# A change to a kernel

A Trainium2 kernel in raw Bass. Each change is traced through the code before it is run; then its result is given, and at the end why.

## The inputs

From the reference program:

~~~python
D_MODEL = 1024
BATCH = 1
SEQ = 1024
DEPTH = 2
GRID_W = 64
CTX_LEN = 256
HEAD_DIM = 64
ROPE_THETA = 10000.0
EPS = 1e-6
ATTN_SCALE = HEAD_DIM ** -0.5
Q_BLOCK = 128
ATT_WIDTH = D_MODEL // 2
ATT_HEADS = ATT_WIDTH // HEAD_DIM
ATT_KV_HEADS = ATT_HEADS // 4
ATT_GROUP = ATT_HEADS // ATT_KV_HEADS
ATT_KV_WIDTH = ATT_KV_HEADS * HEAD_DIM
POOL_WINDOWS = (2, 4, 8, 16)
POOL_WIDTH = D_MODEL // 4
POOL_GROUP_DIM = POOL_WIDTH // len(POOL_WINDOWS)
NA_WIDTH = D_MODEL // 4
NA_HEADS = NA_WIDTH // HEAD_DIM
NA_KH_MAX = 8
NA_KW = 16
MIX_WIDTH = ATT_WIDTH + POOL_WIDTH + NA_WIDTH
IN_SPLITS = (ATT_WIDTH, ATT_KV_WIDTH, ATT_KV_WIDTH, ATT_WIDTH,
             POOL_WIDTH, POOL_WIDTH,
             NA_WIDTH, NA_WIDTH, NA_WIDTH, NA_WIDTH)
IN_OFFSETS = tuple(int(o) for o in np.cumsum((0,) + IN_SPLITS))
IN_WIDTH = IN_OFFSETS[-1]
SPLIT_POINTS = IN_OFFSETS[1:-1]
DEPTH_2 = 1
CHUNK = 64
PLE_DIM = 256
FOX_HEADS = 8
FOX_HEAD_DIM = 64
RWKV_HEADS = 8
DECAY_LORA = 64
def setup_inputs(seed=0):
    out = dict(first_inputs(seed))
    for name, value in second_inputs(seed + 1).items():
        if name != "x":
            out[name + "_2"] = value
    return out
def setup_inputs(seed=0):
    import zlib
    import numpy as np
    out = dict(_drawn_inputs(seed))
    spreads = {}
    factors = {'att_q_gain': 8.0,
     'att_k_gain': 8.0,
     'pool_scale': 3.705,
     'na_q_gain': 8.0,
     'na_k_gain': 8.0,
     'na_rpb': 8.0,
     'k_k_2': 3.84,
     'gn_g_2': 4.255,
     'gn_b_2': 22.029,
     'g_ple_2': 200.0,
     'g_ffn_2': 3.304,
     'conv_b_2': 3.218,
     'p_2': 8.0,
     'w_ple_gate_2': 8.0,
     'w_ple_up_2': 8.0}
    for name, (base, spread) in spreads.items():
        noise = np.random.default_rng([zlib.crc32(name.encode()), seed]).standard_normal(out[name].shape)
        drawn = base * np.exp(spread * noise) if base else spread * noise
        out[name] = __import__('jax').numpy.asarray(drawn.astype(out[name].dtype))
    for name, factor in factors.items():
        out[name] = (out[name] * factor).astype(out[name].dtype)
    return out
~~~

## The kernel

This version passes the check below. Parts that the changes do not touch are left out, as marked.

~~~python
from contextlib import ExitStack
import concourse.bass as bass
import numpy as np
from concourse import mybir
ACT = mybir.ActivationFunctionType
ALU = mybir.AluOpType
AX_X = mybir.AxisListType.X
F32 = mybir.dt.float32
F32R = mybir.dt.float32r
P = 128
D = 1024
KD = D // P
SEQ = 1024
CTX = 256
TOK = SEQ + CTX
HD = 64
GRID_W = 64
ROWS = SEQ // GRID_W
DEPTH = 2
BANK = 512
# ... lines 21 to 25 left out
NA_HEADS = 4
NA_SLOTS = 16
RPB_ROW = 2 * GRID_W - 1
CHUNK = 64
# ... lines 30 to 32 left out
FOX_TILES = 4
C_LOW = 32
R_TILES = 4
R_ALL = 3 * R_TILES + 2
R_HEADS = 2 * R_TILES
N_CHUNKS = SEQ // CHUNK
LEVELS = 6
GN_EPS = 64e-5
DECAY_RATE = float(np.exp(-0.5))
def constants():
    ident = np.eye(P, dtype=np.float32)
# ... lines 44 to 50 left out
    half = 16
    freq = (np.float32(10000.0) ** (-np.arange(half, dtype=np.float32) / np.float32(half))).astype(np.float32)
    t = np.arange(SEQ)
    pos = np.where((np.arange(P) % 64 < 32)[:, None], (t // GRID_W)[None], (t % GRID_W)[None]).astype(np.float32)
    ang = (pos * freq[np.arange(P) % 16][:, None]).astype(np.float32)
    inv = np.zeros((P, 2, TOK), np.float32)
    for tile in range(2):
        for h in range(2):
            w = 2 ** (2 * tile + h + 1)
            for base, n in ((0, SEQ), (SEQ, CTX)):
                i = np.arange(n)
                cnt = np.minimum(i + w // 2 - 1, n - 1) - np.maximum(i - w // 2, 0) + 1
                inv[h * 64:(h + 1) * 64, tile, base:base + n] = (1.0 / cnt)[None]
    c = np.arange(GRID_W)
    c0 = np.clip(c - 8, 0, GRID_W - 16)
# ... lines 66 to 81 stand in the diff
        minus_row[part:part + heads] = np.kron(-np.eye(heads), np.ones((1, P)))
    pick = np.zeros((P, NORM_TILES, 2 * NORM_TILES), np.float32)
    spread = np.zeros((2 * NORM_TILES, NORM_TILES, P), np.float32)
    for tile in range(NORM_TILES):
        for h in range(2):
            pick[h * HD:(h + 1) * HD, tile, 2 * tile + h] = 1.0 / HD
            spread[2 * tile + h, tile, h * HD:(h + 1) * HD] = 1.0
    running = np.ones((P, SEQ), np.float32)
    running[:, ::CHUNK] = 0.0
    return {
        "c_minus_row": minus_row, "c_running": running, "c_pick": pick, "c_spread": spread,
# ... lines 93 to 99 stand in the diff
        self.eng, self.sem, self.n = eng, sem, 0
    def done(self, ins):
        self.n = self.n + 1
        ins.then_inc(self.sem, 1)
        self.eng.wait_ge(self.sem, self.n)
class Program:
    def __init__(self, nc, ins, out, stack):
        self.nc, self.ins, self.out, self.stack = nc, ins, out, stack
        self.acc = stack.enter_context(nc.psum_tensor("acc", [P, 2, 3 * BANK], F32))
        self.aux = stack.enter_context(nc.psum_tensor("aux", [P, 2, BANK], F32))
        self.names = 0
        self.semaphores = []
    def sbuf(self, st, name, shape, dtype=F32, side="left"):
        self.names += 1
        return st.enter_context(self.nc.sbuf_tensor(f"{name}_{self.names}", shape, dtype, side=side))
    def pair(self, st, name, shape, side="left"):
        return (self.sbuf(st, name + "_hi", shape, F32R, side), self.sbuf(st, name + "_lo", shape, F32R, side))
    def sem(self, name):
        self.names += 1
        self.semaphores.append(self.nc.alloc_semaphore(f"{name}_{self.names}"))
        return self.semaphores[-1]
# ... lines 121 to 126 left out
def load(pg, pairs):
    loaded = pg.sem("operands_loaded")
    with pg.nc.Block() as block:
        @block.sync
        def _(sp):
            for dst, src in pairs:
                sp.dma_start(dst, src).then_inc(loaded, 16)
            sp.wait_ge(loaded, 16 * len(pairs))
# ... lines 135 to 141 left out
        self.loaded = [pg.sem("weights_loaded") for _ in range(2)]
        self.rounded, self.parted = pg.sem("weights_rounded"), pg.sem("weights_parted")
        self.first_rounded = pg.sem("first_weights_rounded")
        self.half = nk // 2
        self.half_loaded, self.half_parted = pg.sem("half_loaded"), pg.sem("half_parted")
def stream_weights(sp, tile_of, w, n):
    first = tile_of(0, 0)
    sp.dma_start(w.raw[:, 0, :w.half], first[:, :w.half]).then_inc(w.half_loaded, 16)
    sp.dma_start(w.raw[:, 0, w.half:], first[:, w.half:]).then_inc(w.loaded[0], 16)
# ... lines 151 to 162 left out
    for j, (b, ks, loaded, parted) in enumerate(pieces):
# ... lines 164 to 178 left out
def multiply(nc, pe, w, rhs, acc, chunks, nk, acc_ready, acc_free, n, turns=1):
    hi, lo = rhs
    def product(b, c0, cn, k):
        out, cols, kr = acc[:, b, c0:c0 + cn], slice(c0, c0 + cn), k + b * (turns - 1) * nk
# ... lines 183 to 192 left out
        for c0, cn in chunks:
# ... lines 194 to 207 left out
MAIN = [(0, BANK), (BANK, BANK)]
# ... lines 209 to 211 left out
def gemm_store(pg, w_of, n, rhs, z, chunks, nk=KD, func=None, loads=()):
# ... lines 213 to 216 left out
        acc_ready, acc_free, loaded = pg.sem("acc_ready"), pg.sem("acc_free"), pg.sem("operands_loaded")
# ... lines 218 to 242 left out
def gemm_gate(pg, w_of, n, rhs, y, y0, chunks, func=ACT.Silu):
# ... lines 244 to 277 left out
def gemm_residual(pg, w_of, n, rhs, x, parts, nk, store=None):
# ... lines 279 to 314 left out
def feature_norm(pg, cn, x, h, width, parts, x_dram=None, loads=()):
    nc = pg.nc
    chunks = [c for c in BOTH if c[0] < width]
    with ExitStack() as st:
        sq = pg.sbuf(st, "squares", [P, 2, width])
        total = pg.sbuf(st, "squares_sum", [P, width])
        n_tiles = width // P
# ... lines 322 to 331 left out
        operands = pg.sem("operands_loaded")
# ... lines 333 to 382 left out
                nc.vector.scalar_tensor_tensor(diag[:], cn["ident"][:].unsqueeze(1).to_broadcast([P, n_tiles, P]), float(D),
                                               rstd[:].unsqueeze(2).to_broadcast([P, n_tiles, P]), ALU.mult, ALU.mult).then_inc(diag_ready, 1)
# ... lines 385 to 416 left out
def part_tiles(pg, tiles, dst, loads=()):
# ... lines 418 to 420 left out
    loaded = pg.sem("operands_loaded")
# ... lines 422 to 439 left out
def head_norm(pg, cn, jobs, width, rope):
    nc, I = pg.nc, pg.ins
    chunks = [c for c in BOTH if c[0] < width]
    n = len(jobs)
    heads = 2 * n
    with ExitStack() as st:
# ... lines 446 to 449 left out
        if rope:
            turned, level = pg.sbuf(st, "turned", [P, SEQ]), pg.sbuf(st, "level", [P, SEQ])
        loaded, sq_ready, sq_used = pg.sem("operands_loaded"), pg.sem("squares_ready"), pg.sem("squares_used")
        rms_ready, inverted, spread_ready, normed = pg.sem("rms_ready"), pg.sem("inverted"), pg.sem("spread_ready"), pg.sem("normed")
        rot_ready, rot_used, level_ready, done = pg.sem("rot_ready"), pg.sem("rot_used"), pg.sem("level_ready"), pg.sem("done")
# ... lines 455 to 542 left out
                    mm = nc.tensor.transpose(pg.aux[:, g % 2, j * P:(j + 1) * P], tile, cn["ident"][:])
# ... lines 544 to 550 left out
    def __init__(self, q, maxima, blocks, v, k=None, keys=None, bias=None):
        self.q, self.k, self.keys, self.maxima, self.blocks, self.v, self.bias = q, k, keys, maxima, blocks, v, bias
def pair_attention(pg, cn, pairs, q_cols, totals, ring, beside=None, mask=None):
# ... lines 554 to 557 left out
    exps, blocks, first_exp = [], [], []
    for p, pair in enumerate(pairs):
        first_exp.append(len(exps))
        for q0, qn, tiles in pair.blocks:
# ... lines 562 to 575 left out
    at = 2 * len(exps)
    for b in reversed(range(len(blocks))):
        first, last, p, q0, qn = blocks[b]
        at = min(at - 1, 2 * first - 3)
# ... lines 580 to 588 left out
    order = [task for at in sorted(tasks) if at < 0 for task in tasks[at]]
# ... lines 590 to 623 left out
        inverse = pg.sbuf(st, "inverse", [P, BANK])
# ... lines 625 to 633 left out
        halves = (slice(0, HD), slice(HD, P))
# ... lines 635 to 865 left out
    for g, (u0, count, dst) in enumerate(groups):
# ... lines 867 to 874 left out
        sums = pg.sbuf(st, "sums", [P, 2])
        inv_sums = pg.sbuf(st, "inv_sums", [P, 2])
        turns, value = [pg.aux[:, 0, :]] + [pg.acc[:, b, 2 * BANK:] for b in range(2)], pg.aux[:, 1, :]
# ... lines 878 to 880 left out
        out_ready, out_copied, own = pg.sem("out_ready"), pg.sem("out_copied"), pg.sem("dve_step")
# ... lines 882 to 985 left out
        self.pg, self.cn, self.l, self.mod, self.gains = pg, cn, l, mod, (gain_x, gain_c)
# ... lines 987 to 991 left out
        self.rows = pg.sbuf(st, "rows", [2, self.n * P])
        self.bias = pg.sbuf(st, "bias", [P, self.n])
        self.gain = pg.sbuf(st, "gain", [P, KD])
        self.loaded = [pg.sem("weights_loaded") for _ in range(2)]
        self.small, self.acc_ready, self.copied = pg.sem("small_loaded"), pg.sem("acc_ready"), pg.sem("row_copied")
        self.cond_ready, self.turned, self.own = pg.sem("cond_ready"), pg.sem("turned"), pg.sem("dve_step")
# ... lines 998 to 1000 left out
        tiles = self.pg.ins["w_mod"][self.l, g * self.wide:(g + 1) * self.wide].rearrange("t p k n -> p t k n")
# ... lines 1002 to 1006 left out
        nc, I, l = self.pg.nc, self.pg.ins, self.l
# ... lines 1008 to 1032 left out
            mm = nc.tensor.transpose(self.pg.aux[:, 0, 2 * m:2 * m + 2], self.rows[:, m * P:(m + 1) * P], self.cn["ident"][0:2, 0:2])
# ... lines 1034 to 1036 left out
        step = Counter(dve, self.own)
# ... lines 1038 to 1064 left out
def pooling(pg, l, z, out, parts, modulation_in):
    nc, I = pg.nc, pg.ins
    width = TOK if len(parts) == 2 else SEQ
    chunks = BOTH if len(parts) == 2 else MAIN
    with ExitStack() as st:
        inv = pg.sbuf(st, "inv_count", [P, 2, TOK])
# ... lines 1071 to 1073 left out
        loaded, own, cleared = pg.sem("operands_loaded"), pg.sem("dve_step"), pg.sem("weights_cleared")
        pooled, mixed = pg.sem("pooled"), pg.sem("mixed")
        m = modulation_in(st)
        with nc.Block() as block:
# ... lines 1078 to 1095 left out
            def _(dve):
# ... lines 1097 to 1100 left out
                for s0, n in parts:
# ... lines 1102 to 1104 left out
                    for tile in range(2):
# ... lines 1106 to 1120 left out
                        done = nc.vector.tensor_tensor(z[:, tile, s0:s0 + n], mid, z[:, tile, s0:s0 + n], ALU.subtract)
# ... lines 1122 to 1141 left out
    nc, I = pg.nc, pg.ins
# ... lines 1143 to 1149 left out
        cleared, loaded, own = pg.sem("cleared"), pg.sem("masks_loaded"), pg.sem("dve_step")
# ... lines 1151 to 1194 left out
    nc, I = pg.nc, pg.ins
# ... lines 1196 to 1224 left out
def mixers(pg, cn, l, feats, st, next_modulation):
    nc, I = pg.nc, pg.ins
# ... lines 1227 to 1231 left out
    with ExitStack() as att:
        kv_heads, n_tiles = 2, TOK // P
# ... lines 1234 to 1248 left out
        by_head = lambda t: mix[:, t, 0:2 * BANK].rearrange("p (h n) -> p h n", h=2)
        def query_pair(p):
            kv = p // 2
            maxima = [[(c0, min(428, TOK - c0), []) for c0 in range(0, TOK, 428)] for qb in range(SEQ // P)] + [[(SEQ, CTX, [])] for qb in range(q_ctx)]
            blocks = [(q0, BANK, [(t, 0, False) for t in range(n_tiles)]) for q0, _ in MAIN]
# ... lines 1254 to 1257 left out
        pair_attention(pg, cn, [query_pair(p) for p in range(4)], SEQ + q_ctx * P, [by_head(5), total[:]], 4, by_head(4))
# ... lines 1259 to 1267 left out
    with ExitStack() as na:
# ... lines 1269 to 1280 left out
        inner = pg.sbuf(na, "bias_inner", [P, NA_HEADS, 10, GRID_W])
        na_bias(pg, l, table, inner)
        units, groups = [], []
        for h in range(NA_HEADS):
            lo, kt = h % 2 * HD, 2 + h // 2
            for qb in range(SEQ // P + q_ctx):
                q = z[lo:lo + HD, h // 2, qb * P:(qb + 1) * P]
                v_of = lambda t: v_tok[:, t, h * HD:(h + 1) * HD]
                k_of = lambda c0, cw: z[lo:lo + HD, kt, c0:c0 + cw]
# ... lines 1290 to 1477 left out
def forget_sums(pg, cn, h, c_parts, minus_c):
    nc, I = pg.nc, pg.ins
    n = FOX_TILES * 2
    with ExitStack() as st:
# ... lines 1482 to 1487 left out
        loaded, made, act_step, own = pg.sem("operands_loaded"), pg.sem("logits_made"), pg.sem("act_step"), pg.sem("dve_step")
# ... lines 1489 to 1504 left out
                    mm = nc.tensor.transpose(pg.aux[:, 0, t * n:(t + 1) * n], c_sum[:, t * P:(t + 1) * P], cn["ident"][0:n, 0:n])
# ... lines 1506 to 1535 left out
def forgetting_attention(pg, cn, h, yT):
    nc, I = pg.nc, pg.ins
    n_heads, n_tiles = FOX_TILES * 2, SEQ // P
    with ExitStack() as st:
# ... lines 1540 to 1552 left out
        with ExitStack() as prep:
            gains = pg.sbuf(prep, "gains", [P, 2])
            rows, masks = pg.sbuf(prep, "minus_row", [P, n_heads * P]), pg.sbuf(prep, "causal", [P, 2, P])
# ... lines 1556 to 1564 left out
        def forgetting_pair(p):
# ... lines 1566 to 1575 left out
            blocks = [(q0, BANK, [(t, max(0, t * P - q0), t * P >= q0) for t in range((q0 + BANK) // P)]) for q0, _ in MAIN]
            return Pair(q[:, p, :], maxima, blocks, lambda t, hh: v_tok[:, t, (2 * p + hh) * HD:(2 * p + hh + 1) * HD], k=k[:, p, :],
                        bias=lambda t, hh: minus_c[:, t, 2 * p + hh:2 * p + hh + 1])
        pair_attention(pg, cn, [forgetting_pair(p) for p in range(FOX_TILES)], SEQ,
                       [k[:, 0, :].rearrange("p (h n) -> p h n", h=2), total[:]], 3, mask=causal[:, 1, :])
def round_operands(pg, pairs):
    done = pg.sem("rounded")
# ... lines 1583 to 1588 left out
def rwkv_prepare(pg, cn, z, cols, a_in, b_in, bonus, end_decay):
    nc, I = pg.nc, pg.ins
    with ExitStack() as st:
        lora = pg.sbuf(st, "lora", [P, R_TILES * P])
        running = pg.sbuf(st, "running", [P, SEQ])
        total, before, inv, cur, prev, kk, sq, rk = (
            pg.sbuf(st, k, [P, SEQ]) for k in ("total", "before", "inv_decay", "decay", "prev_decay", "kk", "sq", "r_k"))
        sigs, rates = pg.sbuf(st, "sig", [P, 2, SEQ]), pg.sbuf(st, "rate", [P, 2, SEQ])
        loaded, turned = pg.sem("operands_loaded"), pg.sem("tanh_done")
# ... lines 1598 to 1601 left out
        own = pg.sem("dve_step")
        with nc.Block() as block:
# ... lines 1604 to 1609 left out
            def _(act):
# ... lines 1611 to 1622 left out
                for p in range(R_TILES):
# ... lines 1624 to 1626 left out
                    nc.scalar.activation(sq[:], flat(pg.aux[:]), ACT.Sqrt, scale=float(HD)).then_inc(krms_ready, 1)
# ... lines 1628 to 1632 left out
                    nc.scalar.activation(inv[:], total[:], ACT.Exp, scale=DECAY_RATE).then_inc(decay_ready, 1)
                    nc.scalar.activation(prev[:], before[:], ACT.Exp, scale=-DECAY_RATE).then_inc(decay_ready, 1)
# ... lines 1635 to 1637 left out
            def _(pe):
                pe.wait_ge(loaded, 48)
                pe.wait_ge(turned, 2)
                def low_rank(p):
                    for part, lo, used in ((0, 0, sig_ready), (1, HD, rate_ready)):
                        if p >= 1:
                            pe.wait_ge(used, p)
# ... lines 1645 to 1664 left out
            def _(dve):
                step = Counter(dve, own)
                tt, stt = nc.vector.tensor_tensor, nc.vector.scalar_tensor_tensor
                dve.wait_ge(loaded, 48)
                for p in range(R_TILES):
# ... lines 1670 to 1678 left out
                    nc.vector.tensor_tensor_scan(total[:], running[:], sig, 0.0, ALU.mult, ALU.add).then_inc(total_ready, 1)
                    dve.wait_ge(total_ready, 2 * p + 1)
                    tt(before[:], total[:], sig, ALU.subtract).then_inc(total_ready, 1)
# ... lines 1682 to 1689 left out
                    tt(kk[:], kk[:], sq[:], ALU.mult).then_inc(kk_scaled, 1)
# ... lines 1691 to 1695 left out
                    stt(bonus[:, p, :], flat(pg.aux[:]), float(HD), v, ALU.mult, ALU.mult).then_inc(tile_done, 1)
                dve.wait_ge(tile_done, R_TILES)
            @block.gpsimd
            def _(pool):
                for p in range(R_TILES):
# ... lines 1701 to 1703 left out
                    pool.wait_ge(decay_ready, 3 * p + 3)
                    nc.gpsimd.tensor_tensor(b_in[:, p, :], kk[:], rates[:, p % 2], ALU.mult).then_inc(scaled, 1)
                    nc.gpsimd.tensor_tensor(k, k, inv[:], ALU.mult).then_inc(scaled, 1)
                    pool.wait_ge(scaled, 4 * p + 2)
                    nc.gpsimd.tensor_tensor(b_in[:, p, :], b_in[:, p, :], inv[:], ALU.mult).then_inc(scaled, 1)
                    nc.gpsimd.tensor_tensor(r, r, cur[:], ALU.mult).then_inc(scaled, 1)
# ... lines 1710 to 1723 stand in the diff
        if t + 1 < n_tiles:
            done = 0
            for i, s in enumerate(inner_steps):
                order.append((t + 1, s, None))
                while done < len(outer_steps) and (done + 1) * Q <= (i + 1) * len(outer_steps):
                    order.append((t, None, outer_steps[done]))
                    done += 1
# ... lines 1731 to 1781 stand in the diff
                                c0 = i * BANK + p * P
                                mm = nc.tensor.transpose(dst[:, c0:c0 + P], src[:, p, t * P:(t + 1) * P], cn["ident"][:])
# ... lines 1784 to 1856 stand in the diff
                    if s_in is not None:
                        inner(t, s_in)
                    else:
                        outer(t, *s_out)
            @block.vector
# ... lines 1862 to 1947 stand in the diff
        w = pg.sbuf(st, "w_gate_up", [P, R_TILES * P])
        sq, rstds = pg.sbuf(st, "sq", [P, SEQ]), pg.sbuf(st, "rstd", [P, 2, SEQ])
        eps = pg.sbuf(st, "gn_eps", [P, 1])
        loaded, eps_made = pg.sem("operands_loaded"), pg.sem("eps_made")
        gate_ready, mean_ready, centred, sq_ready = pg.sem("gate_ready"), pg.sem("mean_ready"), pg.sem("centred"), pg.sem("sq_ready")
        var_ready, std_ready, done, own = pg.sem("var_ready"), pg.sem("std_ready"), pg.sem("tile_done"), pg.sem("dve_step")
        with nc.Block() as block:
# ... lines 1955 to 1991 left out
            def _(dve):
                step = Counter(dve, own)
                tt, stt = nc.vector.tensor_tensor, nc.vector.scalar_tensor_tensor
                nc.vector.memset(eps[:], GN_EPS).then_inc(eps_made, 1)
                def centre(p):
                    dve.wait_ge(mean_ready, p + 1)
                    tt(y[:, p, :], y[:, p, :], pg.acc[:, 0, 0:SEQ], ALU.subtract).then_inc(centred, 1)
                centre(0)
                for p in range(R_TILES):
# ... lines 2001 to 2010 left out
                    tt(bonus[:, p, :], bonus[:, p, :], flat(pg.aux[:]), ALU.mult).then_inc(done, 1)
                dve.wait_ge(done, R_TILES)
def feed_forward_up(pg, h, conv, conv_b, t0, n, g):
    nc, I = pg.nc, pg.ins
    w_up = I["w_up_2"]
    hi, lo = g
    with ExitStack() as st:
# ... lines 2018 to 2023 left out
        with nc.Block() as block:
# ... lines 2025 to 2034 left out
            def _(act):
                act.sem_inc(raw_ready, 2)
                with act.Fori(0, n) as i:
                    for b in range(2):
                        act.wait_ge(acc_ready, 2 * i + b + 3)
                        act.wait_ge(raw_used, 2 * i + b + 1)
                        nc.scalar.copy(raw[:, b, 2:], pg.acc[:, b, 0:SEQ]).then_inc(raw_ready, 1)
# ... lines 2042 to 2075 left out
def second_block(pg, cn, x_dram):
    nc, I = pg.nc, pg.ins
    gates_dram = nc.dram_tensor("gates_spill", (P, 2 * KD, SEQ), F32, kind="Internal").ap()
    names = ("g_mix_2", "g_ffn_2", "g_ple_2", "w0_2", "a0_2", "k_k_2", "k_a_2", "r_k_2", "gn_g_2", "gn_b_2", "mu_shift_2", "conv_b_2")
    with ExitStack() as st:
        cols = {k: pg.sbuf(st, k, list(I[k].shape)) for k in names}
        conv = [pg.sbuf(st, "conv_w", [P, 2 * FF_TILES]) for _ in range(3)]
        gain = lambda name: (lambda k: cols[name][:, k:k + 1])
        with ExitStack() as join:
            with ExitStack() as mix:
                y_fox = pg.sbuf(mix, "y_fox", [P, FOX_TILES, SEQ], side="right")
                with ExitStack() as rw:
# ... lines 2088 to 2099 left out
                    a_in, b_in = pg.sbuf(rw, "a_in", [P, R_TILES, SEQ]), pg.sbuf(rw, "b_in", [P, R_TILES, SEQ])
# ... lines 2101 to 2138 left out
def build(nc, ins, out):
    with ExitStack() as stack:
        pg = Program(nc, ins, out, stack)
        cn = {k: pg.sbuf(stack, k, [P, P]) for k in ("ident", "head_mean", "rot", "mean")}
        cn["eps"] = pg.sbuf(stack, "eps", [P, 1])
        pg.ones = pg.sbuf(stack, "ones", [P, 1])
        cn["ident_r"] = pg.sbuf(stack, "ident_rounded", [P, P], F32R)
        made = pg.sem("constants_made")
        loaded = pg.sem("constants_loaded")
# ... lines 2148 to 2179 left out
def lay_out(name, a):
    if name in _TOKENS:
        tokens, width = a.shape[-2:]
# ... lines 2183 to 2218 left out
~~~

## The check

Each version is built for the chip and then run in the instruction-level simulator with its race detector on. The run must end, and the outputs must be finite and agree with the reference within bounds. A version can fail by a data race, a semaphore race, a deadlock, NaN or inf, wrong values, a read of memory that it has not written, or a refusal by the build. The simulator fills memory that was never written with NaN and refuses most reads of bytes that still belong to an earlier tile.

## Change 1, to the kernel above

~~~diff
--- before.py
+++ after.py
@@ -66,16 +66,14 @@
     col = ((c[None] >= c0[:, None]) & (c[None] < c0[:, None] + 16)).astype(np.float32)
     col = np.concatenate([col, col], 0)
     causal = np.where(np.tril(np.ones((P, P), bool)), 0.0, NEG).astype(np.float32)
-    i, tt = np.arange(P)[:, None], np.arange(P)[None]
-    same = (i // CHUNK) == (tt // CHUNK)
-    strict = (same & (i < tt)).astype(np.float32)
-    incl = (same & (i <= tt)).astype(np.float32)
-    levels = []
+    i, tt = np.arange(P)[:, None] % CHUNK, np.arange(CHUNK)[None]
+    lower = []
     m = 1
     while m < CHUNK:
-        lower = (i // (2 * m) == tt // (2 * m)) & (i // m % 2 == 0) & (tt // m % 2 == 1)
-        levels.append(lower.astype(np.float32))
+        lower.append((i // (2 * m) == tt // (2 * m)) & (i // m % 2 == 0) & (tt // m % 2 == 1))
         m *= 2
+    upper = [np.concatenate([half.T for half in np.split(level, 2)], 0) for level in lower]
+    scan = np.stack([i < tt, i <= tt, i == tt] + lower + upper, 1).astype(np.float32)
     heads = FOX_TILES * 2
     minus_row = np.zeros((P, heads * P), np.float32)
     for part in (0, C_LOW):
@@ -93,7 +91,7 @@
         "c_ident": ident, "c_head_mean": head_mean, "c_rot": rot, "c_flip": np.kron(np.eye(2), np.eye(GRID_W)[::-1]).astype(np.float32),
         "c_cos": np.cos(ang).astype(np.float32), "c_sin": np.sin(ang).astype(np.float32),
         "c_inv": inv, "c_colmask": col, "c_causal": np.stack([causal, causal.T], 1),
-        "c_strict": strict, "c_incl": incl, "c_levels": np.stack(levels, 1),
+        "c_scan": scan,
     }
 class Counter:
     def __init__(self, eng, sem):
@@ -1710,14 +1708,15 @@
                 pool.wait_ge(scaled, 4 * R_TILES)
 def rwkv_scan(pg, cn, z, a_in, b_in, end_decay):
     nc, I = pg.nc, pg.ins
-    H, n_tiles = R_HEADS, SEQ // P
-    AB, AK, RB, RK, TURN_BK, TURN_V, FIRST = range(7)
-    inner_steps = [AB, AK, RB, RK, TURN_BK, TURN_V, FIRST]
-    for j in range(1, LEVELS):
-        inner_steps += [("g", j)] + ([("t", j)] if j < LEVELS - 1 else []) + [("tt", j)]
+    H, n_tiles, pairs = R_HEADS, SEQ // P, R_TILES
+    AB, TURN_AB, AK, RB, RK, TURN_BK, TURN_V = range(7)
+    inner_steps = [AB, TURN_AB, AK, TURN_V, ("n", 0), ("nt", 0), RB, ("g", 1), ("p", 1), RK, ("n", 1), ("nt", 1), TURN_BK]
+    for j in range(2, LEVELS - 1):
+        inner_steps += [("g", j), ("p", j), ("n", j), ("nt", j)]
+    inner_steps += [("p", LEVELS - 1), ("nt", LEVELS - 1)]
     Q = len(inner_steps)
     at = {s: i for i, s in enumerate(inner_steps)}
-    at["g", 0] = at[FIRST]
+    by_act = [s in (TURN_AB, TURN_V) or (isinstance(s, tuple) and s[0] in ("g", "p")) for s in inner_steps]
     outer_steps = [(ci, s) for ci in range(2) for s in range(4)]
     order = [(0, s, None) for s in inner_steps]
     for t in range(n_tiles):
@@ -1731,51 +1730,77 @@
         else:
             order += [(t, None, s) for s in outer_steps]
     with ExitStack() as st:
-        masks = {k: pg.sbuf(st, k, [P, P]) for k in ("strict", "incl")}
-        levels = pg.sbuf(st, "levels", [P, LEVELS, P])
-        ab_t = pg.sbuf(st, "ab_t", [P, H, P])
-        level_t = pg.sbuf(st, "level_t", [P, 2, H, P])
-        inv = pg.sbuf(st, "inverse", [P, H, P])
-        inv_t = pg.sbuf(st, "inverse_t", [P, 2, H, P])
-        g_sb = pg.sbuf(st, "g", [P, H, P])
-        ak_t, rb_t, rk_t = (pg.sbuf(st, k, [P, 2, H, P]) for k in ("ak_t", "rb_t", "rk_t"))
+        masks = pg.sbuf(st, "masks", [P, 3 + 2 * LEVELS, CHUNK])
+        strict, incl, eye = (masks[:, i, :] for i in range(3))
+        ab_t, ab = pg.sbuf(st, "ab_t", [P, 2, H, CHUNK]), pg.sbuf(st, "ab", [P, 2, H, CHUNK])
+        level_t, level = pg.sbuf(st, "level_t", [P, 2, H, CHUNK]), pg.sbuf(st, "level", [P, 2, H, CHUNK])
+        inv, inv_t = pg.sbuf(st, "inverse", [P, 2, H, CHUNK]), pg.sbuf(st, "inverse_t", [P, 2, H, CHUNK])
+        whole_t = pg.sbuf(st, "whole_inverse_t", [P, 2, H, CHUNK])
+        g_sb, p_sb = pg.sbuf(st, "g", [P, H, CHUNK]), pg.sbuf(st, "p", [P, H, CHUNK])
+        ak_t, rb_t, rk_t = (pg.sbuf(st, k, [P, 2, H, CHUNK]) for k in ("ak_t", "rb_t", "rk_t"))
         tok = pg.sbuf(st, "token_major", [P, 2, 3, R_TILES * P])
-        x_sb, u_sb = pg.sbuf(st, "x", [P, H * CHUNK]), pg.sbuf(st, "u", [P, H * CHUNK])
+        x_sb, u_sb = pg.sbuf(st, "x", [P, pairs, CHUNK]), pg.sbuf(st, "u", [P, H, CHUNK])
         state = pg.sbuf(st, "state", [P, R_TILES, P])
-        region = [pg.acc[:, b, 0:SEQ] for b in range(2)]
-        by_head = [r.rearrange("p (h n) -> p h n", h=H) for r in region]
-        ps_x, ps_u = pg.aux[0:CHUNK, 0, :], pg.aux[0:CHUNK, 1, :]
-        ps_s, ps_y = pg.acc[:, 0, SEQ:SEQ + BANK], pg.acc[0:CHUNK, 1, SEQ:SEQ + BANK]
-        loaded, made, used = pg.sem("masks_loaded"), pg.sem("inner_made"), pg.sem("inner_used")
-        level_ready, start_ready, pool_step = pg.sem("level_ready"), pg.sem("inverse_started"), pg.sem("pool_step")
+        region = [pg.acc[:, b, 0:2 * BANK] for b in range(2)]
+        blocks = [r.rearrange("p (b n) -> p b n", b=2)[:, :, 0:pairs * CHUNK] for r in region]
+        ps_x, ps_s = (pg.aux[:, b, 0:pairs * CHUNK].rearrange("p (a n) -> p a n", n=CHUNK) for b in range(2))
+        ps_u = pg.aux[:, :, pairs * CHUNK:2 * pairs * CHUNK]
+        ps_y = [pg.acc[:, b, 2 * BANK:2 * BANK + pairs * CHUNK].rearrange("p (a n) -> p a n", n=CHUNK) for b in range(2)]
+        loaded, made = pg.sem("masks_loaded"), pg.sem("inner_made")
+        used = (pg.sem("used_by_dve"), pg.sem("used_by_act"))
+        level_t_ready, level_ready = pg.sem("level_t_ready"), pg.sem("level_ready")
         x_ready, x_copied, u_ready, u_copied = pg.sem("x_ready"), pg.sem("x_copied"), pg.sem("u_ready"), pg.sem("u_copied")
         sum_ready, state_ready, y_ready, y_copied = pg.sem("sum_ready"), pg.sem("state_ready"), pg.sem("y_ready"), pg.sem("y_copied")
         own = pg.sem("dve_step")
-        def head(ap, h, t):
-            return ap[h % 2 * HD:(h % 2 + 1) * HD, h // 2, t * P:(t + 1) * P]
-        def slot(h):
-            return h % 2 * (H // 2) + h // 2
-        r_of = lambda h, t: head(z[:, 0:R_TILES, :], h, t)
-        k_of = lambda h, t: head(z[:, R_TILES:2 * R_TILES, :], h, t)
-        a_of = lambda h, t: head(a_in, h, t)
-        b_of = lambda h, t: head(b_in, h, t)
+        halves = (slice(0, CHUNK), slice(CHUNK, P))
+        def wait_used(eng, t, s):
+            act, i = by_act[at[s]], at[s]
+            per_tile, before = sum(b == act for b in by_act), sum(b == act for b in by_act[:i + 1])
+            eng.wait_ge(used[act], t * per_tile + before)
         with nc.Block() as block:
             @block.sync
             def _(sp):
-                sp.dma_start(masks["strict"][:], I["c_strict"]).then_inc(loaded, 16)
-                sp.dma_start(masks["incl"][:], I["c_incl"]).then_inc(loaded, 16)
-                sp.dma_start(levels[:], I["c_levels"]).then_inc(loaded, 16)
+                sp.dma_start(masks[:], I["c_scan"]).then_inc(loaded, 16)
             @block.tensor
             def _(pe):
+                def by_feature(out, lhs, rhs, t):
+                    for p in range(pairs):
+                        for odd in range(2):
+                            for ci in range(2):
+                                tokens = slice(t * P + ci * CHUNK, t * P + (ci + 1) * CHUNK)
+                                mm = nc.tensor.matmul(out[halves[ci], odd, p * CHUNK:(p + 1) * CHUNK], lhs[halves[odd], p, tokens],
+                                                      rhs[halves[odd], p, tokens], start=True, stop=True)
+                    return mm
+                def by_chunk(out, lhs, rhs):
+                    for p in range(pairs):
+                        for ci in range(2):
+                            for odd in range(2):
+                                mm = nc.tensor.matmul(out[halves[odd], ci, p * CHUNK:(p + 1) * CHUNK], lhs(halves[ci], odd * pairs + p),
+                                                      rhs(halves[ci], odd * pairs + p), start=True, stop=True)
+                    return mm
+                def by_parity(out, lhs, rhs):
+                    for p in range(pairs):
+                        for odd in range(2):
+                            for ci in range(2):
+                                mm = nc.tensor.matmul(out[halves[ci], odd, p * CHUNK:(p + 1) * CHUNK], lhs(halves[odd], ci * pairs + p),
+                                                      rhs(halves[odd], ci * pairs + p), start=True, stop=True)
+                    return mm
                 def inner(t, s):
                     q = t * Q + at[s]
-                    dst, heads = region[q % 2], by_head[q % 2]
+                    dst, out = region[q % 2], blocks[q % 2]
                     if q >= 2:
-                        pe.wait_ge(used, q - 1)
+                        wait_used(pe, (q - 2) // Q, inner_steps[(q - 2) % Q])
+                    of = lambda ap: (lambda rows, i: ap[rows, i, :])
+                    identity = lambda rows, i: eye[rows, :]
                     if s in (AB, AK, RB, RK):
-                        lhs, rhs = {AB: (b_of, a_of), AK: (k_of, a_of), RB: (b_of, r_of), RK: (k_of, r_of)}[s]
-                        for h in range(H):
-                            mm = nc.tensor.matmul(heads[:, slot(h)], lhs(h, t), rhs(h, t), start=True, stop=True)
+                        r, k = z[:, 0:R_TILES, :], z[:, R_TILES:2 * R_TILES, :]
+                        lhs, rhs = {AB: (b_in, a_in), AK: (k, a_in), RB: (b_in, r), RK: (k, r)}[s]
+                        mm = by_feature(out, lhs, rhs, t)
+                    elif s == TURN_AB:
+                        if t == 0:
+                            pe.wait_ge(loaded, 16)
+                        wait_used(pe, t, AB)
+                        mm = by_chunk(out, of(ab_t[:, t % 2]), identity)
                     elif s == TURN_BK:
                         for i, src in enumerate((b_in, z[:, R_TILES:2 * R_TILES, :])):
                             for p in range(R_TILES):
@@ -1784,73 +1809,81 @@
                     elif s == TURN_V:
                         for p in range(R_TILES):
                             mm = nc.tensor.transpose(dst[:, p * P:(p + 1) * P], z[:, 2 * R_TILES + p, t * P:(t + 1) * P], cn["ident"][:])
-                    elif s == FIRST:
-                        pe.wait_ge(level_ready, t * LEVELS + 1)
-                        for h in range(H):
-                            mm = nc.tensor.matmul(heads[:, h], level_t[:, t * LEVELS % 2, h, :], cn["ident"][:], start=True, stop=True)
                     else:
                         kind, j = s
                         if kind == "g":
+                            pe.wait_ge(level_t_ready, t * (LEVELS - 1) + j + 1)
+                            wait_used(pe, t, ("n", j - 1))
+                            mm = by_chunk(out, of(level_t[:, (t * (LEVELS - 1) + j) % 2]), of(inv[:, (j - 1) % 2]))
+                        elif kind == "p":
                             pe.wait_ge(level_ready, t * LEVELS + j + 1)
-                            pe.wait_ge(used, t * Q + (at[FIRST] if j == 1 else at["t", j - 1]) + 1)
+                            wait_used(pe, t, ("nt", j - 1))
+                            mm = by_parity(out, of(level[:, (t * LEVELS + j) % 2]), of(inv_t[:, (j - 1) % 2]))
+                        elif kind == "n":
+                            if j == 0:
+                                pe.wait_ge(level_ready, t * LEVELS + 1)
+                                mm = by_parity(out, identity, of(level[:, t * LEVELS % 2]))
+                            else:
+                                wait_used(pe, t, ("g", j))
+                                wait_used(pe, t, ("nt", j - 1))
+                                mm = by_parity(out, of(inv_t[:, (j - 1) % 2]), of(g_sb))
+                        elif j == 0:
+                            pe.wait_ge(level_t_ready, t * (LEVELS - 1) + 1)
+                            mm = by_chunk(out, identity, of(level_t[:, t * (LEVELS - 1) % 2]))
                         else:
-                            pe.wait_ge(used, t * Q + at["g", j] + 1)
-                            if j == 1:
-                                pe.wait_ge(start_ready, t + 1)
-                            else:
-                                pe.wait_ge(used, t * Q + at["tt", j - 1] + 1)
-                        for h in range(H):
-                            lhs, rhs = {"g": (level_t[:, (t * LEVELS + j) % 2, h, :], inv[:, h, :]),
-                                        "t": (inv_t[:, t % 2, h, :], g_sb[:, h, :]),
-                                        "tt": (g_sb[:, h, :], inv_t[:, t % 2, h, :])}[kind]
-                            mm = nc.tensor.matmul(heads[:, h], lhs, rhs, start=True, stop=True)
+                            wait_used(pe, t, ("p", j))
+                            wait_used(pe, t, ("n", j - 1))
+                            mm = by_chunk(out, of(inv[:, (j - 1) % 2]), of(p_sb))
                     mm.then_inc(made, 1)
                 def outer(t, ci, s):
-                    n, b = 2 * t + ci, t % 2
-                    rows, cols = slice(ci * CHUNK, (ci + 1) * CHUNK), slice(ci * CHUNK, (ci + 1) * CHUNK)
+                    n, b, rows = 2 * t + ci, t % 2, halves[ci]
                     pair = lambda ap, p: ap[:, p, n * CHUNK:(n + 1) * CHUNK]
-                    mine = lambda h: slice(h * CHUNK, (h + 1) * CHUNK)
-                    value = lambda h: tok[rows, b, 2, h * HD:(h + 1) * HD]
+                    both = [(p, odd) for p in range(pairs) for odd in range(2)]
+                    column = lambda p, odd: slice((2 * p + odd) * HD, (2 * p + odd + 1) * HD)
                     if s == 0:
                         pe.wait_ge(state_ready, n + 1)
-                        pe.wait_ge(used, t * Q + at[TURN_V] + 1)
+                        wait_used(pe, t, AK)
+                        wait_used(pe, t, TURN_V)
                         if n >= 1:
                             pe.wait_ge(x_copied, n)
-                        for p in range(R_TILES):
-                            nc.tensor.matmul(ps_x[:, p * P:(p + 1) * P], pair(a_in, p), state[:, p, :],
+                            pe.wait_ge(u_copied, n)
+                        for p, odd in both:
+                            nc.tensor.matmul(ps_x[halves[odd], p, :], pair(a_in, p), state[:, p, odd * HD:(odd + 1) * HD],
                                              start=(p == 0), stop=False, skip_group_check=True)
-                        for h in range(H):
-                            mm = nc.tensor.matmul(ps_x[:, mine(h)], ak_t[rows, b, slot(h), cols], value(h),
+                        for p, odd in both:
+                            mm = nc.tensor.matmul(ps_x[halves[odd], p, :], ak_t[rows, b, odd * pairs + p, :], tok[rows, b, 2, column(p, odd)],
                                                   start=False, stop=True, skip_group_check=True)
                         mm.then_inc(x_ready, 1)
                     elif s == 1:
-                        if n >= 1:
-                            pe.wait_ge(y_copied, 2 * n)
-                        for h in range(H):
-                            nc.tensor.matmul(ps_y[:, mine(h)], state[:, h // 2, h % 2 * HD:(h % 2 + 1) * HD], pair(z, h // 2),
-                                             start=(h == 0), stop=False, skip_group_check=True)
-                        for h in range(H):
-                            nc.tensor.matmul(ps_y[:, mine(h)], value(h), rk_t[rows, b, slot(h), cols],
+                        wait_used(pe, t, RK)
+                        wait_used(pe, t, TURN_BK)
+                        for p, odd in both:
+                            nc.tensor.matmul(ps_s[halves[odd], p, :], tok[rows, b, 1, column(p, odd)], tok[rows, b, 2, column(p, odd)],
+                                             start=(p == 0), stop=False, skip_group_check=True)
+                        if n >= 2:
+                            pe.wait_ge(y_copied, n - 1)
+                        for p, odd in both:
+                            nc.tensor.matmul(ps_y[n % 2][halves[odd], p, :], state[:, p, odd * HD:(odd + 1) * HD], pair(z, p),
+                                             start=(p == 0), stop=False, skip_group_check=True)
+                        for p, odd in both:
+                            nc.tensor.matmul(ps_y[n % 2][halves[odd], p, :], tok[rows, b, 2, column(p, odd)], rk_t[rows, b, odd * pairs + p, :],
                                              start=False, stop=False, skip_group_check=True)
-                        for p in range(R_TILES):
-                            nc.tensor.matmul(ps_s[:, p * P:(p + 1) * P], tok[rows, b, 1, p * P:(p + 1) * P],
-                                             tok[rows, b, 2, p * P:(p + 1) * P], start=(p == 0), stop=False, skip_group_check=True)
                     elif s == 2:
                         pe.wait_ge(x_copied, n + 1)
-                        pe.wait_ge(used, (t + 1) * Q)
-                        if n >= 1:
-                            pe.wait_ge(u_copied, n)
-                        for h in range(H):
-                            mm = nc.tensor.matmul(ps_u[:, mine(h)], inv_t[rows, b, slot(h), cols], x_sb[rows, mine(h)], start=True, stop=True)
+                        wait_used(pe, t, ("nt", LEVELS - 1))
+                        for p, odd in both:
+                            mm = nc.tensor.matmul(ps_u[rows, odd, p * CHUNK:(p + 1) * CHUNK], whole_t[halves[odd], b, ci * pairs + p, :],
+                                                  x_sb[halves[odd], p, :], start=False, stop=True, skip_group_check=True)
                         mm.then_inc(u_ready, 1)
                     else:
                         pe.wait_ge(u_copied, n + 1)
-                        for p in range(R_TILES):
-                            mm = nc.tensor.matmul(ps_s[:, p * P:(p + 1) * P], tok[rows, b, 0, p * P:(p + 1) * P],
-                                                  u_sb[rows, p * P:(p + 1) * P], start=False, stop=True, skip_group_check=True)
+                        wait_used(pe, t, RB)
+                        for p, odd in both:
+                            mm = nc.tensor.matmul(ps_s[halves[odd], p, :], tok[rows, b, 0, column(p, odd)], u_sb[rows, odd * pairs + p, :],
+                                                  start=False, stop=True, skip_group_check=True)
                         mm.then_inc(sum_ready, 1)
-                        for h in range(H):
-                            mm = nc.tensor.matmul(ps_y[:, mine(h)], u_sb[rows, mine(h)], rb_t[rows, b, slot(h), cols],
+                        for p, odd in both:
+                            mm = nc.tensor.matmul(ps_y[n % 2][halves[odd], p, :], u_sb[rows, odd * pairs + p, :], rb_t[rows, b, odd * pairs + p, :],
                                                   start=False, stop=True, skip_group_check=True)
                         mm.then_inc(y_ready, 1)
                 for t, s_in, s_out in order:
@@ -1862,86 +1895,110 @@
             def _(dve):
                 step = Counter(dve, own)
                 tt = nc.vector.tensor_tensor
-                across = lambda m: m.unsqueeze(1).to_broadcast([P, H, P])
+                across = lambda m: m.unsqueeze(1).unsqueeze(1).to_broadcast([P, 2, pairs, CHUNK])
+                four = lambda ap: ap.rearrange("p (b a) n -> p b a n", b=2)
                 nc.vector.memset(state[:], 0.0).then_inc(state_ready, 1)
-                dve.wait_ge(loaded, 48)
+                dve.wait_ge(loaded, 16)
                 def inner(t, s):
                     q, b = t * Q + at[s], t % 2
-                    src, heads = region[q % 2], by_head[q % 2]
+                    src = region[q % 2]
+                    heads = blocks[q % 2].rearrange("p b (a n) -> p b a n", n=CHUNK)
                     dve.wait_ge(made, q + 1)
                     if s == AB:
-                        op = tt(ab_t[:], heads, across(masks["strict"][:]), ALU.mult)
+                        if t >= 2:
+                            dve.wait_ge(level_t_ready, (t - 1) * (LEVELS - 1))
+                        op = tt(four(ab_t[:, b]), heads, across(strict), ALU.mult)
                     elif s in (AK, RB, RK):
                         if t >= 2 and s == AK:
                             dve.wait_ge(y_ready, 2 * (t - 1))
-                        dst, m = {AK: (ak_t, "strict"), RB: (rb_t, "incl"), RK: (rk_t, "incl")}[s]
-                        op = tt(dst[:, b], heads, across(masks[m][:]), ALU.mult)
+                        dst, m = {AK: (ak_t, strict), RB: (rb_t, incl), RK: (rk_t, incl)}[s]
+                        op = tt(four(dst[:, b]), heads, across(m), ALU.mult)
                     elif s == TURN_BK:
                         op = nc.vector.tensor_copy(tok[:, b, 0:2, :], src.rearrange("p (a n) -> p a n", a=2))
-                    elif s == TURN_V:
-                        op = nc.vector.tensor_copy(tok[:, b, 2, :], src[:, 0:BANK])
-                    elif s == FIRST:
-                        op = tt(inv[:], heads, across(cn["ident"][:]), ALU.add)
-                    elif s[0] == "g":
-                        op = nc.vector.tensor_copy(g_sb[:], heads)
-                    elif s[0] == "t":
-                        op = tt(inv[:], inv[:], heads, ALU.add)
                     else:
-                        op = tt(inv_t[:, b], inv_t[:, b], heads, ALU.add)
-                    op.then_inc(used, 1)
+                        kind, j = s
+                        if kind == "n":
+                            before = across(eye) if j == 0 else four(inv[:, (j - 1) % 2])
+                            op = tt(four(inv[:, j % 2]), before, heads, ALU.add)
+                        else:
+                            before = across(eye) if j == 0 else four(inv_t[:, (j - 1) % 2])
+                            op = tt(four(whole_t[:, b] if j == LEVELS - 1 else inv_t[:, j % 2]), before, heads, ALU.add)
+                    op.then_inc(used[0], 1)
                 def outer(t, ci, s):
                     n = 2 * t + ci
                     if s == 3:
                         dve.wait_ge(sum_ready, n + 1)
                         if n >= 1:
                             dve.wait_ge(state_ready, n + 1)
-                        sums = ps_s.rearrange("p (a n) -> p a n", a=R_TILES)
-                        step.done(tt(state[0:HD, :, 0:HD], state[0:HD, :, 0:HD], sums[0:HD, :, 0:HD], ALU.add))
-                        step.done(tt(state[HD:P, :, HD:P], state[HD:P, :, HD:P], sums[HD:P, :, HD:P], ALU.add))
+                        for odd in range(2):
+                            block = state[halves[odd], :, odd * HD:(odd + 1) * HD]
+                            step.done(tt(block, block, ps_s[halves[odd]], ALU.add))
                         tt(state[:], state[:], end_decay[:, :, n:n + 1].to_broadcast([P, R_TILES, P]), ALU.mult).then_inc(state_ready, 1)
                 for t, s_in, s_out in order:
-                    if s_in is not None:
+                    if s_in is None:
+                        outer(t, *s_out)
+                    elif not by_act[at[s_in]]:
                         inner(t, s_in)
-                    else:
-                        outer(t, *s_out)
             @block.scalar
             def _(act):
-                for t, s_in, s_out in order:
-                    if s_out is None:
-                        continue
-                    ci, s = s_out
-                    n, rows = 2 * t + ci, slice(ci * CHUNK, (ci + 1) * CHUNK)
+                def inner(t, s):
+                    q, b = t * Q + at[s], t % 2
+                    act.wait_ge(made, q + 1)
+                    heads = blocks[q % 2]
+                    flat_of = lambda ap: ap.rearrange("p (b a) n -> p b (a n)", b=2)
+                    if s == TURN_V:
+                        if t >= 2:
+                            act.wait_ge(y_ready, 2 * (t - 1))
+                        op = nc.scalar.copy(tok[:, b, 2, :], region[q % 2][:, 0:BANK])
+                    elif s == TURN_AB:
+                        if t >= 2:
+                            act.wait_ge(level_ready, (t - 1) * LEVELS)
+                        op = nc.scalar.copy(flat_of(ab[:, b]), heads)
+                    else:
+                        op = nc.scalar.copy(flat_of(g_sb[:] if s[0] == "g" else p_sb[:]), heads)
+                    op.then_inc(used[1], 1)
+                def outer(t, ci, s):
+                    n, rows = 2 * t + ci, halves[ci]
                     if s == 0:
                         act.wait_ge(x_ready, n + 1)
-                        nc.scalar.copy(x_sb[rows, :], ps_x).then_inc(x_copied, 1)
+                        nc.scalar.copy(x_sb[:], ps_x).then_inc(x_copied, 1)
                     elif s == 2:
                         act.wait_ge(u_ready, n + 1)
-                        nc.scalar.copy(u_sb[rows, :], ps_u).then_inc(u_copied, 1)
+                        nc.scalar.copy(u_sb[rows].rearrange("p (b a) n -> p b (a n)", b=2), ps_u[rows]).then_inc(u_copied, 1)
                     elif s == 3:
                         act.wait_ge(y_ready, n + 1)
-                        tokens = slice(n * CHUNK, (n + 1) * CHUNK)
-                        heads = ps_y.rearrange("p (a b n) -> p a b n", b=2, n=CHUNK)
-                        for odd in range(2):
-                            nc.scalar.copy(a_in[odd * HD:(odd + 1) * HD, :, tokens], heads[:, :, odd, :]).then_inc(y_copied, 1)
+                        nc.scalar.copy(a_in[:, :, n * CHUNK:(n + 1) * CHUNK], ps_y[n % 2]).then_inc(y_copied, 1)
+                for t, s_in, s_out in order:
+                    if s_in is None:
+                        outer(t, *s_out)
+                    elif by_act[at[s_in]]:
+                        inner(t, s_in)
+                act.wait_ge(y_copied, N_CHUNKS)
             @block.gpsimd
             def _(pool):
-                pool.wait_ge(loaded, 48)
-                across = lambda m: m.unsqueeze(1).to_broadcast([P, H, P])
-                def level(t, j):
+                pool.wait_ge(loaded, 16)
+                across = lambda i: masks[:, 3 + i, :].unsqueeze(1).to_broadcast([P, H, CHUNK])
+                def transposed(t, j):
+                    n = t * (LEVELS - 1) + j
+                    if n >= 2:
+                        before_t, before_j = (n - 2) // (LEVELS - 1), (n - 2) % (LEVELS - 1)
+                        pool.wait_ge(made, before_t * Q + at[("g", before_j) if before_j else ("nt", 0)] + 1)
+                    nc.gpsimd.tensor_tensor(level_t[:, n % 2], ab_t[:, t % 2], across(j), ALU.mult).then_inc(level_t_ready, 1)
+                def straight(t, j):
                     n = t * LEVELS + j
                     if n >= 2:
-                        pool.wait_ge(made, (n - 2) // LEVELS * Q + at["g", (n - 2) % LEVELS] + 1)
-                    nc.gpsimd.tensor_tensor(level_t[:, n % 2], ab_t[:], across(levels[:, j, :]), ALU.mult).then_inc(level_ready, 1)
+                        before_t, before_j = (n - 2) // LEVELS, (n - 2) % LEVELS
+                        pool.wait_ge(made, before_t * Q + at[("p", before_j) if before_j else ("n", 0)] + 1)
+                    nc.gpsimd.tensor_tensor(level[:, n % 2], ab[:, t % 2], across(LEVELS + j), ALU.mult).then_inc(level_ready, 1)
                 for t in range(n_tiles):
-                    pool.wait_ge(used, t * Q + at[AB] + 1)
-                    level(t, 0)
-                    pool.wait_ge(level_ready, t * LEVELS + 1)
-                    if t >= 2:
-                        pool.wait_ge(y_ready, 2 * (t - 1))
-                    nc.gpsimd.tensor_tensor(inv_t[:, t % 2], level_t[:, t * LEVELS % 2], across(cn["ident"][:]), ALU.add).then_inc(start_ready, 1)
-                    pool.wait_ge(start_ready, t + 1)
+                    wait_used(pool, t, AB)
+                    transposed(t, 0)
+                    wait_used(pool, t, TURN_AB)
+                    straight(t, 0)
                     for j in range(1, LEVELS):
-                        level(t, j)
+                        if j < LEVELS - 1:
+                            transposed(t, j)
+                        straight(t, j)
 def rwkv_finish(pg, cn, z, cols, y, bonus):
     nc, I = pg.nc, pg.ins
     with ExitStack() as st:
~~~

### Trace

1. The hunks in order.
   - Constants: `strict`, `incl`, `levels` become one `scan` array of shape [128, 3 + 6 + 6, 64].
   - The dictionary: `c_scan` replaces three keys.
   - Step list: new `inner_steps`, and `by_act` splits evacuation between DVE and ACT.
   - Buffers: 64-wide blocks, new `ab`, `level`, `p_sb`, `whole_t`; `ps_x`, `ps_s`, `ps_u` share the two `aux` banks; `ps_y` takes two `acc` banks; `used` becomes two semaphores.
   - PE: three 64x64 product helpers and a rewritten `inner` and `outer`.
   - DVE, ACT, Pool: evacuation and level masks rewritten.

2. Constants. `i` is [128,1] modulo 64 and `tt` is [1,64], so each of `i < tt`, `i <= tt`, `i == tt` is [128,64]. `lower` has 6 entries (m = 1..32); `upper` transposes each 64x64 half. The stack on axis 1 gives 15 planes, matching `masks` [P, 3 + 2 * LEVELS, CHUNK]. One load gives 16, and DVE, Pool and PE wait 16. PE's wait stands in `TURN_AB` at t = 0, before any read of `eye`.

3. Steps. The first list has 13 entries, j = 2..4 adds 12, the tail adds 2: Q = 27. Odd Q makes a step's region change between tiles, but PE, DVE and ACT all use `q = t * Q + at[s]` and `region[q % 2]`. Outer steps enter when (done+1)*27 <= (i+1)*8: the first after i = 3, the eighth after i = 26. All eight are placed.

4. Space: the listed old buffers other than `tok` and `state` total 61440 bytes a partition. The new ones total 51968. There is no growth.

5. Is the algebra of the inverse intact? `ab_t[halves[ci], odd*4+p]` holds rows i, columns t. `TURN_AB` through `by_chunk` puts its transpose at `[halves[odd], ci*4+p]`, which is `ab`.
   - `("n",0)`: `by_parity` moves L0 to [ci, odd] and DVE adds `eye`. `("nt",0)` does likewise for the transpose at [odd, ci].
   - g: `level_t.T @ inv` = L·inv at [odd, ci]. n: `inv_t.T @ g` = inv·L·inv at [ci, odd].
   - p: `level.T @ inv_t` = L'·inv' at [ci, odd]. nt: `inv.T @ p` = inv'·L'·inv' at [odd, ci].
   Each lands in the layout of the tile it is added to. At j = 5 only p and nt run, giving `whole_t`; no later step needs `inv` of level 5 or `g` 5. So `level_t` needs 5 levels, as `LEVELS - 1` counts.

6. Outer algebra. `ps_x[halves[odd], p]` gets a'·state plus ak'·v. `ps_u[rows, odd, p]` gets `whole_t.T @ x` with K on `halves[odd]`, where `x_sb` has the same rows. `u_sb[rows]` slot is odd*4+p, as `s == 3` reads it. `ps_s[halves[odd], p]` is 64x64 and DVE adds it to `state[halves[odd], :, odd * HD:...]`, the diagonal block. `ps_y` is value by token, and ACT copies all 128 partitions to `a_in[:, :, n*64:...]`.

7. Are the bits right where `ps_u` uses `start=False`? `ps_x` at p = 0 starts once for each `odd`, covering partitions 0-63 and 64-127 of aux bank 0. The Trainium skill (PSUM) says a `first_mm` clears the bits of the whole 2 KiB bank on the quadrants written. Thus columns 256-511 of bank 0 are clear; `ps_s` at p = 0 does the same to bank 1 in `s == 1`. Neither group then writes columns 256-511, so `ps_u` overwrites in both banks, each n. Its earlier bits from n-1 are cleared anew. Within `ps_x` the two starts touch different quadrants, so the odd = 1 start does not clear the odd = 0 partial. p >= 1 finds clear bits and overwrites, then the second loop adds. In `ps_y`, start is on its own bank, n % 2.

8. Do row tiles collide? The Trainium skill (PSUM) warns that two TensorE writes from different row tiles to one bank collide.
   - `by_feature` and `by_parity`: K rows `halves[odd]`, bank `odd`. `by_chunk`: K rows `halves[ci]`, bank `ci`. Each bank sees one row tile.
   - `ps_u`: K `halves[odd]`, aux bank `odd`. `ps_x`, `ps_s`, `ps_y` short products all use `rows` = ci.
   - Changes of row tile: bank 0 from `ps_x` to `ps_u` is parted by `x_copied`; bank 1 from `ps_s` to `ps_u` by the K=128 `ps_y` products and the same wait; `ps_u` to `s == 3` by `u_copied`; `s == 3` to n+1 by `state_ready`.
   - `ps_y[n % 2]` always has the same ci.

9. Engine against engine on a bank.
   - `ps_x` in bank 0 is read by ACT while PE writes bank 1 and `acc`; `s == 2` waits `x_copied, n + 1`.
   - ACT reads `ps_u` in both banks; PE returns to aux in `s == 3` after `u_copied, n + 1`. DVE reads `ps_s` only after `sum_ready`, later still.
   - PE re-enters aux in `s == 0` of n+1 after `state_ready, n + 2`, which follows the DVE adds.
   - `ps_y`: n = 2 waits `y_copied >= 1`, the copy of n = 0; n = 15 waits 14, the copy of n = 13. The two are acc banks 2 and 5.
   - Regions: `wait_used` for q-2 counts the engine that evacuated that step, `t * per_tile + before`; each semaphore has one incrementing engine. For q = 27 (AB, t = 1), q-2 = 25 is `("p",5)`, an ACT step.

10. SBUF reuse.
   - `ab_t`: AB at t = 2 waits `level_t_ready >= 5`, all of tile 0's Pool reads. `TURN_AB` of t-2 precedes in PE, covered by `made`. `ab`: t = 2 waits `level_ready >= 6`.
   - `level_t` n = 2: waits `made` of `("nt",0)`, reader of n = 0. n = 5 is (1,0): waits `("g",3)` of tile 0. `level` n = 7: waits `("p",5)` of tile 0.
   - `inv[j % 2]`: PE's readers of level j-2 are `g` j-1 and `nt` j-1, both earlier than `n` j on PE; DVE waits `made` of `n` j. Next tile's `n` 0 follows `nt` 5.
   - `g_sb` is read by `n` j before `g` j+1; `p_sb` by `nt` j before `p` j+1.
   - `ak_t` at t = 2 waits `y_ready >= 2`, tile 0; `rb_t`, `rk_t`, `tok[0:2]` follow it on DVE, and ACT's V copy has its own wait. `whole_t` at t is written after `made` of `nt` 5, later on PE than `s == 2` of t-2.

11. DVE reading its own output: the Trainium skill (VectorE) says the drain does not make that safe. `n` j reads `inv` j-1; its `made` follows PE's `g` j, which waited `used` of `n` j-1. `nt` j likewise goes through `p` j. State adds go through `step.done`, and the multiply follows both.

12. Deadlock. Tile 0: AB, TURN_AB, then Pool makes level 0 of both kinds, then n0, nt0, g1, p1. Pool's `transposed(0,2)` needs nt0, `straight(0,3)` needs p1, `transposed(0,4)` needs g2, `straight(0,5)` needs p3; each precedes its consumer. `n0` at t = 1 needs Pool past `straight(0,5)`, which needs only p3 and ab. PE, ACT and DVE walk one `order`, and no wait points forward in it.

13. Legality. DVE operands have at most three free dimensions, e.g. [P, 2, 4, 64], where the skill gives `tensor_tensor` 3-D patterns; partitions are counted apart from the step pairs. One PSUM input each. Pool reads only SBUF. Matmul starts are at partition 0 or 64, outputs 64 columns in one bank. All first reads have writers: `u_sb[rows]` is filled for the same rows.

14. Weighing. No fault was reached. The riskiest new access is `ps_u` with `start=False`, sharing banks with `ps_x` and `ps_s`; it is closed by `start=(p == 0)` on both halves of each bank earlier in the same n. The remaining doubt is in builder limits on the four-dimensional views. The forecast is a pass.

Verdict before the run: it passes the check (chance of passing: 86 in 100).

### Result

The version failed with a data race.

~~~text
PsumBankConflict: PSUM bank conflict (core 0): PE WRITE(aux) and the earlier PE WRITE(aux) both use PSUM bank 7, partitions 0-31, and nothing orders them: the earlier instruction is PE instruction #13977 and engine PE is only synchronized with PE instructions through #13970. PSUM collision: two Tensor Engine matmuls from different row tiles (stationary operands at SBUF partitions 0 and 64, tiling mode 64x64) write the same PSUM bank quadrant (partitions 0-63 and 0-63) without ordering. The PE array runs different row tiles of one tiling mode concurrently; on trn2 this is NRT error 1004 (PSUM_COLLISION) at 4 or more fp32 columns per matmul and silently wrong sums at 1-2 columns.
Prior Instruction I-22933 :  PE Matmult out=[dt.float32@aux_set+704:[[1024, 64], [1, 64]]] in=[dt.float32@token_major_750_set+2944:[[3072, 64], [1, 64]], dt.float32@token_major_750_set+2432:[[3072, 64], [1, 64]]] start_tensor_calc=False stop_tensor_calc=False tile_size=(64, 64) tile_position=(0, 0) 
Current Instruction I-22955 :  PE Matmult out=[dt.float32@aux_set+768:[[1024, 64], [1, 64]]] in=[dt.float32@x_751_set+16384:[[256, 64], [1, 64]], dt.float32@whole_inverse_t_744_set+66048:[[1024, 64], [1, 64]]] start_tensor_calc=False stop_tensor_calc=True tile_size=(64, 64) tile_position=(64, 0) 
~~~

## Trying a fix

Both instructions write aux bank 1 on partitions 0-63. The earlier is the `ps_s` product p = 3, odd = 0 (aux+704), stationary rows 0-63; the current one is `ps_u` p = 0, odd = 1 (aux+768), stationary rows 64-127. `s == 2` waits `x_copied`, whose chain starts at `x_ready`, seven instructions before #13977: exactly #13970. Step 8 let the K=128 `ps_y` products and this wait part them; neither does. Earlier tiles get `wait_used` of inner steps issued after `ps_s`; tile 7 has none, and n = 14 fails. The new `ps_u` line, with K at `halves[odd]`, set it off. `ps_u` needs completion of `ps_s`. `sum_ready` can count that half too, without another semaphore: PE waits 2n + 1, DVE 2n + 2. The other row-tile changes have ordering waits.

~~~diff
--- before.py
+++ after.py
@@ -1859,6 +1859,7 @@
                         wait_used(pe, t, TURN_BK)
                         for p, odd in both:
-                            nc.tensor.matmul(ps_s[halves[odd], p, :], tok[rows, b, 1, column(p, odd)], tok[rows, b, 2, column(p, odd)],
-                                             start=(p == 0), stop=False, skip_group_check=True)
+                            mm = nc.tensor.matmul(ps_s[halves[odd], p, :], tok[rows, b, 1, column(p, odd)], tok[rows, b, 2, column(p, odd)],
+                                                  start=(p == 0), stop=False, skip_group_check=True)
+                        mm.then_inc(sum_ready, 1)
                         if n >= 2:
                             pe.wait_ge(y_copied, n - 1)
@@ -1871,4 +1872,5 @@
                     elif s == 2:
                         pe.wait_ge(x_copied, n + 1)
+                        pe.wait_ge(sum_ready, 2 * n + 1)
                         wait_used(pe, t, ("nt", LEVELS - 1))
                         for p, odd in both:
@@ -1928,5 +1930,5 @@
                     n = 2 * t + ci
                     if s == 3:
-                        dve.wait_ge(sum_ready, n + 1)
+                        dve.wait_ge(sum_ready, 2 * n + 2)
                         if n >= 1:
                             dve.wait_ge(state_ready, n + 1)
~~~

The last `ps_s` product of `s == 1` now raises `sum_ready` to 2n + 1, and `ps_u` waits for it, so all eight products precede the other row tile. `s == 3` raises it to 2n + 2 for DVE. The next increment follows `state_ready` n + 2, which DVE gives after its wait, so no semaphore race opens. No buffer or semaphore is added. What remains is a fault in the last two chunks or in values, hidden until now. Chance of passing: 85 in 100.

The patched version passed the check.

The patch cures the fault: `ps_u` now waits for the completion of the eight `ps_s` products. The patched kernel was not run on a chip. "neither does" is shown for the checker only as regards the K = 128 products. The patch also holds `ps_u` behind these sums at odd = 0, which writes the other bank, and at ci = 1, where the bank 1 products share one row tile; neither case needs the wait. Issuing the first sums before `ps_x`, with their waits, should also serve; that was not run.

## Why change 1 failed

The deciding rule, that two row tiles of one tiling mode must not write one bank quadrant unordered, is in the message, and step 8 had stated it, without the mode and the quadrant. Before change 1 `ps_s` lay in `acc`, and `ps_x` and `ps_u` each had an aux bank of their own.

Harm on a chip is unclear: sixteen `ps_y` products stand between, eight with K = 128.

The trace in hindsight. Step 8 went wrong. It asked the right question and closed it with "bank 1 from `ps_s` to `ps_u` by the K=128 `ps_y` products and the same wait". The source of that wait was not traced back to its increment in `s == 0`. That the K = 128 products order two row tiles was assumed; intervening work on the queue was taken as completion, and the checker does not count it. The first sum loop in `s == 1` had no increment at all.

Step 3 counted the interleaving but never followed the last tile. Step 14 looked at the right buffer, `ps_u`, for its written bits only. The recounted figures hold: Q = 27, the space sums 61440 and 51968, and `("p",5)` at index 25.

To carry over. When matmuls from different row tiles of one tiling mode write one PSUM bank and quadrant, the writes must be ordered: trace each wait back to the exact matmul whose completion it proves, and do so in the last, uninterleaved iteration too. Later matmuls on the queue are not that proof to the checker.
